# A change to a kernel

A Trainium2 kernel in Tile. Each change is traced through the code before it is run; then its result is given, and at the end why.

## The inputs

From the reference program:

~~~python
D_MODEL = 1024
BATCH = 1
SEQ = 256
DEPTH = 2
DN_HEADS = 8
DN_DK = 128
DN_DV = 128
DN_CONV = 4
DN_CHUNK = 64
SB_HEADS = 8
SB_DH = 64
SB_BLOCK = 128
D_FF = 3584
N_EXPERTS = 8
TOP_K = 2
MOE_BLOCK = 128
EPS = 1e-6
N_DENSE = (DEPTH + 1) // 2
N_MOE = DEPTH // 2
N_BRANCH = 2
DN_QK = DN_HEADS * DN_DK
DN_V = DN_HEADS * DN_DV
SB_W = SB_HEADS * SB_DH
_WIDTHS = (2 * DN_QK + DN_V, DN_V, DN_HEADS, DN_HEADS, SB_W, SB_W, SB_W, N_BRANCH * D_MODEL)
IN_COLS = sum(_WIDTHS)
SPLIT_AT = tuple(int(s) for s in np.cumsum(_WIDTHS)[:-1])
kernel_name = "hybrid_deltanet_stickbreaking_moe_adaln"
_drawn_inputs = setup_inputs
def setup_inputs(seed: int = 0) -> dict:
    key = jax.random.key(seed)
    ks = jax.random.split(key, 26)
    f32 = jnp.float32
    def nrm(k, shape, scale):
        return jax.random.normal(k, shape, f32) * scale
    L = DEPTH
    dt = jnp.exp(jax.random.uniform(ks[9], (L, DN_HEADS), f32, math.log(1e-3), math.log(1e-1)))
    return {
        "x": nrm(ks[0], (BATCH, SEQ, D_MODEL), 1.0),
        "c": nrm(ks[1], (BATCH, D_MODEL), 1.0),
        "ada_w": nrm(ks[2], (L, D_MODEL, 6 * D_MODEL), 0.5 * D_MODEL ** -0.5),
        "ada_b": nrm(ks[3], (L, 6 * D_MODEL), 0.02),
        "norm_mix": 1.0 + nrm(ks[4], (L, D_MODEL), 0.05),
        "norm_ffn": 1.0 + nrm(ks[5], (L, D_MODEL), 0.05),
        "w_in": nrm(ks[6], (L, D_MODEL, IN_COLS), D_MODEL ** -0.5),
        "conv_w": nrm(ks[7], (L, DN_CONV, 2 * DN_QK + DN_V), DN_CONV ** -0.5),
        "dn_a_log": jnp.log(jax.random.uniform(ks[8], (L, DN_HEADS), f32, 1.0, 16.0)),
        "dn_dt_bias": dt + jnp.log(-jnp.expm1(-dt)),
        "dn_out_norm": 1.0 + nrm(ks[10], (L, DN_DV), 0.05),
        "w_up_dn": nrm(ks[11], (L, DN_V, D_MODEL), DN_V ** -0.5),
        "w_up_sb": nrm(ks[12], (L, SB_W, D_MODEL), SB_W ** -0.5),
        "w_out": nrm(ks[13], (L, D_MODEL, D_MODEL), D_MODEL ** -0.5),
        "ffn_w1": nrm(ks[14], (N_DENSE, D_MODEL, D_FF), D_MODEL ** -0.5),
        "ffn_w3": nrm(ks[15], (N_DENSE, D_MODEL, D_FF), D_MODEL ** -0.5),
        "ffn_w2": nrm(ks[16], (N_DENSE, D_FF, D_MODEL), D_FF ** -0.5),
        "router_w": nrm(ks[17], (N_MOE, D_MODEL, N_EXPERTS), D_MODEL ** -0.5),
        "router_b": nrm(ks[18], (N_MOE, N_EXPERTS), 0.01),
        "moe_w1": nrm(ks[19], (N_MOE, N_EXPERTS, D_MODEL, D_FF), D_MODEL ** -0.5),
        "moe_w3": nrm(ks[20], (N_MOE, N_EXPERTS, D_MODEL, D_FF), D_MODEL ** -0.5),
        "moe_w2": nrm(ks[21], (N_MOE, N_EXPERTS, D_FF, D_MODEL), D_FF ** -0.5),
        "final_norm": 1.0 + nrm(ks[22], (D_MODEL,), 0.05),
    }
def setup_inputs(seed=0):
    import zlib
    import numpy as np
    out = dict(_drawn_inputs(seed))
    spreads = {}
    factors = {'norm_mix': 2.989, 'dn_out_norm': 5.083, 'router_b': 32.734, 'norm_ffn': 4.529}
    for name, (base, spread) in spreads.items():
        noise = np.random.default_rng([zlib.crc32(name.encode()), seed]).standard_normal(out[name].shape)
        drawn = base * np.exp(spread * noise) if base else spread * noise
        out[name] = __import__('jax').numpy.asarray(drawn.astype(out[name].dtype))
    for name, factor in factors.items():
        out[name] = (out[name] * factor).astype(out[name].dtype)
    return out
~~~

## The kernel

This version passes the check below. Parts that the changes do not touch are left out, as marked.

~~~python
from collections import deque
from contextlib import ExitStack, contextmanager
from itertools import chain
import numpy as np
import concourse.bass as bass
import concourse.tile as tile
from concourse import mybir
from concourse._compat import with_exitstack
F32 = mybir.dt.float32
F32R = mybir.dt.float32r
BF16 = mybir.dt.bfloat16
I32 = mybir.dt.int32
U32 = mybir.dt.uint32
AF = mybir.ActivationFunctionType
ALU = mybir.AluOpType
AX = mybir.AxisListType
P = 128
S = 256
D = 1024
KC = D // P
H = 8
HP = H // 2
CH = 64
NCH = S // CH
DEPTH = 2
DFF = 3584
NE = 8
SBH = 8
SBD = 64
EPS = 1e-6
NEG = -1e30
C_K, C_V, C_Z, C_BA, C_SQ, C_SK, C_SV, C_GD, C_GS = 1024, 2048, 3072, 4096, 4112, 4624, 5136, 5648, 6672
CST = {}
def constants():
    cols, at = [], 0
    def put(name, a):
        nonlocal at
        CST[name] = (at, at + a.shape[1])
        at += a.shape[1]
        cols.append(a.astype(np.float32))
    p = np.arange(P)[:, None]
    j = np.arange(P)[None, :]
    c = p % CH
    e = np.arange(CH)[None, :]
    put("ident", p == j)
    put("t64", c <= e)
    put("sl", e < c)
# ... lines 48 to 51 left out
    put("before", p < j)
    put("iota", np.broadcast_to(j, (P, P)))
    CST["kept"] = (0, at)
    tri = np.where(p < j, 0.0, NEG)
    put("mask", np.concatenate([tri, np.zeros((P, P)), tri], axis=1))
    return np.ascontiguousarray(np.concatenate(cols, axis=1))
_CST = constants()
@with_exitstack
def trunk_kernel(
    ctx: ExitStack,
    tc: tile.TileContext,
    x_in, c_in, ada_w, ada_b, norm_mix, norm_ffn, w_in, conv_w, dn_a_log, dn_dt_bias, dn_out_norm,
    w_up_dn, w_up_sb, w_out, ffn_w1, ffn_w3, ffn_w2, router_w, router_b, moe_w1, moe_w3, moe_w2,
    final_norm, cst_in, out, tap=lambda name, ap: None, stop=None,
):
    nc = tc.nc
    V, A, G, T = nc.vector, nc.scalar, nc.gpsimd, nc.tensor
    pc = ctx.enter_context(tc.tile_pool(name="pc", bufs=1))
    pw = ctx.enter_context(tc.tile_pool(name="pw", bufs=1))
    fixed = dict(raw=3, sm=28)
    phase_m = dict(hi=3, lo=3, r8=4, r4=2, f8=6, f4=6, t2=6, i2=5, s2=4)
    banks_m = dict(g=2, s=2, a=3, v=1)
    phase_f = dict(raw2=3, hi=6, lo=6, r8=2, f4=4, t2=4, t2r=4)
    phase_b = dict(raw2=2, hi=5, lo=5, r8=4, f8=1, f4=4, t2=5, t2r=4, xn=2, pe=4, pte=2)
    pools = dict(raw=pw, sm=pc)
    bufs = dict(fixed)
    uid = [0]
    def mk(tag, shape, dt=F32):
        uid[0] += 1
        import sys
        fr=sys._getframe(1)
        while fr.f_code.co_name in ('bank','sm'): fr=fr.f_back
        return pools[tag].tile(shape, dt, tag=tag, name=f"{tag}_{fr.f_code.co_name}{fr.f_lineno}_{uid[0]}", bufs=bufs[tag])
    @contextmanager
    def phase(name, tags, banks):
        with (
            tc.tile_pool(name=name, bufs=1) as pool,
            tc.tile_pool(name=name + "p", bufs=1, space=bass.MemoryType.PSUM) as pp,
        ):
            for t, n in tags.items():
                pools[t], bufs[t] = pool, n
            for t, n in banks.items():
                pools[t], bufs[t] = pp, n
            yield
        for t in tags:
            del pools[t]
    def bank(tag):
        return mk(tag, [P, 512])
    def sm(shape, dt=F32):
        n = int(np.prod(shape[1:]))
        t = mk("sm", [P, 16], dt)
        r = t[:, :n]
        if len(shape) == 3:
            r = r.rearrange("p (a b) -> p a b", b=shape[2])
        return r
    csil = pc.tile([P, KC], F32, tag="csil", name="csil")
    nc.scalar.dma_start(csil, c_in[0].rearrange("(k p) -> p k", p=P))
    A.activation(csil, csil, AF.Silu)
    kept = CST["kept"][1]
    cst = pc.tile([P, kept], F32, tag="cst", name="cst")
    nc.scalar.dma_start(cst, cst_in[:, 0:kept])
    C = {k: cst[:, a:b] for k, (a, b) in CST.items() if b <= kept}
    ident = C["ident"]
    ones = pc.tile([P, P], F32, tag="ones", name="ones")
    G.memset(ones, 1.0)
    identb = pc.tile([P, P], BF16, tag="identb", name="identb")
    maskb = pc.tile([P, 3 * P], BF16, tag="maskb", name="maskb")
    A.copy(identb, ident)
    x = pc.tile([P, 2, D], F32, tag="x", name="x")
    nc.scalar.dma_start(x, x_in[0].rearrange("(b p) d -> p b d", p=P))
    cols = [pc.tile([P, 80], F32, tag=f"cols{l}", name=f"cols{l}") for l in range(DEPTH)]
    convc = [pc.tile([P, 4, 24], F32, tag=f"conv{l}", name=f"conv{l}") for l in range(DEPTH)]
    hrow = pc.tile([P, 2, 2 * H], F32, tag="hrow", name="hrow")
# ... lines 125 to 138 left out
        ps = bank("a")
# ... lines 140 to 145 left out
    modc = [pc.tile([P, 48], F32, tag=f"mod{l}", name=f"mod{l}") for l in range(DEPTH)]
    def ada_unit(l, m, acc, q):
        raw = mk("raw", [P, 2048])
        rv = raw.rearrange("p (k n) -> p k n", n=D)
# ... lines 150 to 152 left out
        for k in range(2):
# ... lines 154 to 156 left out
            else:
                V.scalar_tensor_tensor(acc, rv[:, k, :], s, acc, ALU.mult, ALU.add)
    def ada_end(l, m, acc):
        ps = bank("a")
        for j in range(KC):
            T.matmul(ps[:, j : j + 1], acc[:, j * P : (j + 1) * P], ones[:, 0:1], start=True, stop=True)
        V.tensor_add(modc[l][:, m * KC : (m + 1) * KC], ps[:, 0:KC], cols[l][:, m * KC : (m + 1) * KC])
    ada_todo = []
    def ada_queue(l, mods):
        for m in mods:
            acc = []
            for q in range(4):
                def unit(l=l, m=m, q=q, acc=acc):
                    if q == 0:
                        acc.append(mk("f4", [P, D]))
                    ada_unit(l, m, acc[0], q)
                    if q == 3:
                        ada_end(l, m, acc[0])
                ada_todo.append(unit)
    def ada_tick(n=1):
        for _ in range(n):
            if ada_todo:
                ada_todo.pop(0)()
    awc = [pc.tile([P, 2, KC], F32, tag=f"aw{l}", name=f"aw{l}") for l in range(DEPTH)]
    def rsqrt(v, shape):
        n = int(np.prod(shape[1:]))
        y, a, b = sm([P, n]), sm([P, n]), sm([P, n])
        V.tensor_scalar(y.bitcast(I32), v.bitcast(I32), -0.5, 1597463007.0, ALU.mult, ALU.add)
        for _ in range(3):
            V.tensor_mul(a, y, y)
            V.scalar_tensor_tensor(b, a, -0.5, v, ALU.mult, ALU.mult)
            V.scalar_tensor_tensor(y, b, 1.5, y, ALU.add, ALU.mult)
        return y
    turn = [0]
    def load(src, kc, n):
        turn[0] += 1
        raw = mk("raw2" if "raw2" in pools and turn[0] % 2 else "raw", [P, 2048])
        rv = raw[:, : kc * n].rearrange("p (k n) -> p k n", n=n)
        nc.sync.dma_start(rv, src)
        return rv
    def split(part, kc, n):
        hi = mk("hi", [P, 1024], F32R)
        lo = mk("lo", [P, 1024], F32R)
        hv = hi[:, : kc * n].rearrange("p (k n) -> p k n", n=n)
        lv = lo[:, : kc * n].rearrange("p (k n) -> p k n", n=n)
        A.copy(hv, part)
        V.tensor_sub(lv, part, hv.bitcast(F32))
        return hv, lv
    pieces = deque()
    def fill(n):
        for _ in range(n):
            while pieces and next(pieces[0], pieces) is pieces:
                pieces.popleft()
    def drain(gens):
        for g in gens:
            for _ in g:
                pass
    def until(g):
        while g in pieces:
            fill(1)
    def gemm_t(src, kc, n, act, each):
        xh, xl = act
        rv = load(src.rearrange("(k p) n -> p k n", p=P), kc, n)
        for b0 in range(n // 256):
            ps = bank("g")
            pv = ps.rearrange("p (b t) -> p b t", t=S)
            for b in range(2):
                cb = 2 * b0 + b
                hv, lv = split(rv[:, :, cb * P : (cb + 1) * P], kc, P)
                for k in range(kc):
                    T.matmul(pv[:, b, :], hv[:, k, :], xh[:, k, :], start=(k == 0), stop=False)
                for k in range(kc):
                    T.matmul(pv[:, b, :], hv[:, k, :], xl[:, k, :], start=False, stop=False)
                for k in range(kc):
                    T.matmul(pv[:, b, :], lv[:, k, :], xh[:, k, :], start=False, stop=(k == kc - 1))
                if b == 0:
                    yield
            each(b0, pv)
            yield
    def gemm_n(src, act, each):
        xh, xl = act
        rv = load(src.rearrange("(k p) n -> p k n", p=P), KC, 256)
        parts = [split(rv[:, 4 * q : 4 * q + 4, :], 4, 256) for q in range(2)]
        ps = bank("g")
        pv = ps.rearrange("p (b t) -> p b t", t=256)
        for b in range(2):
            w = slice(b * P, (b + 1) * P)
            for q, (hv, lv) in enumerate(parts):
                for i in range(4):
                    k = 4 * q + i
                    T.matmul(pv[:, b, :], xh[:, k, w], hv[:, i, :], start=(k == 0), stop=False)
                    T.matmul(pv[:, b, :], xl[:, k, w], hv[:, i, :], start=False, stop=False)
                for i in range(4):
                    k = 4 * q + i
                    T.matmul(pv[:, b, :], xh[:, k, w], lv[:, i, :], start=False, stop=(k == KC - 1))
            if b == 0:
                yield
        each(pv)
        yield
    ssp = pc.tile([P, 2, 4], F32, tag="ssp", name="ssp")
    def sumsq(b, w, part):
        junk = mk("t2", [P, 512])[:, : w.stop - w.start]
        A.activation(junk, x[:, b, w], AF.Square, accum_out=ssp[:, b, part : part + 1])
    def inv_rms(parts):
        v = sm([P, 2])
        V.tensor_reduce(v, ssp[:, :, 0:parts], AX.X, ALU.add)
        V.tensor_scalar(v, v, 1.0 / D, EPS, ALU.mult, ALU.add)
        return rsqrt(v, [P, 2])
    def unit_rows(parts):
        r = inv_rms(parts)
        xn = []
        for b in range(2):
            t = mk("f4", [P, D])
            V.tensor_scalar(t, x[:, b, :], r[:, b : b + 1], None, ALU.mult)
            xn.append(t)
        return xn
    def normed(l, first, xn):
        m_sh, m_sc = (0, 1) if first else (3, 4)
        w0 = 48 if first else 56
        aw = awc[l][:, 0 if first else 1]
        V.scalar_tensor_tensor(
            aw, modc[l][:, m_sc * KC : (m_sc + 1) * KC], 1.0, cols[l][:, w0 : w0 + KC], ALU.add, ALU.mult
        )
        hh = mk("r8", [P, KC, S], F32R)
        hl = mk("r8", [P, KC, S], F32R)
        for g in range(KC // 2):
            ps = bank("a")
            pv = ps.rearrange("p (k t) -> p k t", t=S)
            for k in range(2):
                for b in range(2):
                    kc = 2 * g + k
                    T.transpose(pv[:, k, b * P : (b + 1) * P], xn[b][:, kc * P : (kc + 1) * P], ident)
            h32 = mk("t2", [P, 512]).rearrange("p (k t) -> p k t", t=S)
            affine(hh[:, 2 * g : 2 * g + 2, :], hl[:, 2 * g : 2 * g + 2, :], h32, pv, l, 0 if first else 1, m_sh, 2 * g)
        return hh, hl
    def affine(hi, lo, h32, pv, l, i, m_sh, kc0):
        for k in range(2):
            aw = awc[l][:, i, kc0 + k : kc0 + k + 1]
            sh = modc[l][:, m_sh * KC + kc0 + k : m_sh * KC + kc0 + k + 1]
            A.activation(hi[:, k, :], pv[:, k, :], AF.Identity, bias=sh, scale=aw)
            V.tensor_scalar(h32[:, k, :], pv[:, k, :], aw, sh, ALU.mult, ALU.add)
        V.tensor_sub(lo, h32, hi.bitcast(F32))
    def narrow_weights(src, n):
        raw = mk("t2", [P, 512])[:, : KC * n].rearrange("p (k n) -> p k n", n=n)
        nc.scalar.dma_start(raw, src.rearrange("(k p) n -> p k n", p=P))
        w = mk("hi", [P, 1024], F32R)
        G.memset(w.bitcast(F32), 0.0)
        wv = w.rearrange("p (k n) -> p k n", n=P)
        A.copy(wv[:, :, 0:n], raw)
        V.tensor_sub(wv[:, :, n : 2 * n], raw, wv[:, :, 0:n].bitcast(F32))
        return wv
    def narrow(wv, n, act):
        ps = bank("a")
        for i, part in enumerate(act):
            for k in range(KC):
                T.matmul(ps[:, 0:S], wv[:, k, :], part[:, k, :], start=(i == 0 and k == 0), stop=(i == 1 and k == KC - 1))
        t = mk("t2", [P, 512])
        A.copy(t[0 : 2 * n, 0:S], ps[0 : 2 * n, 0:S])
        ps = bank("a")
        for b in range(2):
            T.transpose(ps[:, 2 * n * b : 2 * n * (b + 1)], t[0 : 2 * n, b * P : (b + 1) * P], ident[0 : 2 * n, 0 : 2 * n])
        return ps[:, 0 : 4 * n].rearrange("p (b h n) -> p b n h", b=2, h=2)
    def gate_rows(l, m):
        gt = mk("f4", [P, D])
        for j in range(2):
            ps = bank("a")
            for i in range(4):
                kc = 4 * j + i
                dg = mk("t2", [P, 512])[:, :P]
                V.tensor_scalar(dg, ident, modc[l][:, m * KC + kc : m * KC + kc + 1], None, ALU.mult)
                T.matmul(ps[:, i * P : (i + 1) * P], ones, dg, start=True, stop=True)
            A.copy(gt[:, j * 512 : (j + 1) * 512], ps)
        return gt
    def mixer(l, act, wba):
        wl = w_in[l]
        ba = pc.tile([P, 2, 16], F32, tag="ba", name=f"ba{l}")
        V.tensor_reduce(ba, narrow(wba, 16, act), AX.X, ALU.add)
        bg = pc.tile([P, 2, 16], F32, tag="bg", name=f"bg{l}")
        e0, e1, e2 = sm([P, 2, H]), sm([P, 2, H]), sm([P, 2, H])
        A.activation(e0, ba[:, :, 0:H], AF.Exp, scale=-1.0)
        V.tensor_scalar(e0, e0, 1.0, None, ALU.add)
        V.reciprocal(bg[:, :, 0:H], e0)
        nega = sm([P, H])
        A.activation(nega, hrow[:, l, H : 2 * H], AF.Exp)
        V.tensor_tensor(e1, ba[:, :, H : 2 * H], hrow[:, l, 0:H].unsqueeze(1).broadcast_to([P, 2, H]), ALU.add)
        A.activation(e2, e1, AF.Abs)
        A.activation(e2, e2, AF.Exp, scale=-1.0)
        A.activation(e2, e2, AF.Ln, bias=1.0)
        V.scalar_tensor_tensor(e1, e1, 0.0, e2, ALU.max, ALU.add)
        V.scalar_tensor_tensor(
            bg[:, :, H : 2 * H], e1, -1.0, nega.unsqueeze(1).broadcast_to([P, 2, H]), ALU.mult, ALU.mult
        )
        hs = pc.tile([P, 6, HP, NCH], F32, tag="hs", name=f"hs{l}")
        pks = [bank("a")[:, 0:24].rearrange("p (k q n) -> p k q n", n=2, q=HP) for _ in range(2)]
        for n in range(NCH):
            pk = pks[n % 2]
            r = slice((n % 2) * CH, (n % 2) * CH + CH)
            for hp in range(2):
                o = slice(hp * CH, hp * CH + CH)
                bsl = bg[r, n // 2, hp : H : 2]
                gsl = bg[r, n // 2, H + hp : 2 * H : 2]
# ... lines 358 to 391 left out
        elast = pc.tile([P, NCH, H], F32, tag="elast", name=f"elast{l}")
# ... lines 393 to 395 left out
        A.activation(df, df, AF.Exp, scale=-1.0)
# ... lines 397 to 427 left out
        def natural(ct):
            ps = bank("v")
            pn = ps.rearrange("p (n d) -> p n d", d=P)
            for n in range(NCH):
                T.transpose(pn[:, n, :], ct[:, n].rearrange("p h c -> p (h c)"), ident)
            return pn
        def inv_norm(ct):
            sqr = mk("t2", [P, NCH, P])
            A.activation(sqr, ct.rearrange("p n h c -> p n (h c)"), AF.Square)
            ps = bank("s")
            for n in range(NCH):
                T.matmul(ps[:, n : n + 1], sqr[:, n, :], ones[:, 0:1], start=True, stop=True)
            v = sm([P, NCH])
            V.tensor_scalar(v, ps[:, 0:NCH], EPS, None, ALU.add)
            return rsqrt(v, [P, NCH])
# ... lines 443 to 452 left out
        def on_q(p, pv):
            ct = qT[:, p]
            conv(pv, 2 * p, ct)
            rq = inv_norm(ct)
            V.tensor_scalar(rqs[:, p], rq, float(P**-0.5), None, ALU.mult)
        def on_v(p, pv):
            ct = mk("t2", [P, NCH, 2, CH])
            conv(pv, 16 + 2 * p, ct)
            pn = natural(ct)
            V.tensor_tensor(vb[:, p], pn, beta[:, p].unsqueeze(2).broadcast_to([P, NCH, P]), ALU.mult)
# ... lines 463 to 465 left out
        def proj(base, u, each):
            yield from gemm_t(wl[:, base + 256 * u : base + 256 * u + 256], KC, 256, act, lambda _, pv: each(u, pv))
        def z_unit(u):
            yield from proj(C_Z, u, lambda u, pv: A.activation(zs[:, 2 * u : 2 * u + 2, :], pv, AF.Silu))
            ada_tick()
        def sq_unit(u):
            if u == 0:
                late["sqk"] = mk("f8", [P, 8, S])
            yield from proj(
                C_SQ, u,
                lambda u, pv: A.activation(late["sqk"][:, 2 * u : 2 * u + 2, :], pv, AF.Copy, scale=SBD**-0.5),
            )
        def sk_unit(u):
            yield from proj(C_SK, u, lambda u, pv: A.copy(late["sqk"][:, 4 + 2 * u : 6 + 2 * u, :], pv))
        def sv_unit(u):
            yield from gemm_n(wl[:, C_SV + 256 * u : C_SV + 256 * u + 256], act,
                              lambda pv: A.copy(sv[:, :, 256 * u : 256 * u + 256], pv))
# ... lines 483 to 489 left out
        def inner(f, src, dec, dst):
            pv = bank("a").rearrange("p (i e) -> p i e", e=CH)
            for i in range(8):
                q, n = 2 * f + i // NCH, i % NCH
                for hp in range(2):
                    o = slice(hp * CH, hp * CH + CH)
                    T.matmul(pv[o, i, :], kT[:, q, n, hp, :], src[:, q, n, hp, :], start=True, stop=True)
            V.tensor_tensor(dst[:, 8 * f : 8 * f + 8], pv, dec[:, 8 * f : 8 * f + 8], ALU.mult)
        def inner_q():
            for f in range(2):
                inner(f, qT, du, qk)
                for p in (2 * f, 2 * f + 1):
                    V.tensor_tensor(qT[:, p], qT[:, p], er[:, p], ALU.mult)
                    V.tensor_tensor(kn[:, p], kn[:, p], egl[:, p].unsqueeze(2).broadcast_to([P, NCH, P]), ALU.mult)
                yield
# ... lines 505 to 507 left out
        def blocks(lhsT, rhs):
            pv = bank("a").rearrange("p (i e) -> p i e", e=CH)
            for i in range(8):
                for hp in range(2):
                    o = slice(hp * CH, hp * CH + CH)
                    T.matmul(pv[o, i, :], lhsT[o, i, :], rhs[o, i, :], start=True, stop=True)
            return pv
# ... lines 515 to 589 left out
        def gs_unit(u):
            if u == 0:
                late["ms"] = mk("f8", [P, KC, S])
            yield from proj(
                C_GS, u, lambda u, pv: A.copy(late["ms"][:, 2 * u : 2 * u + 2, :], pv)
            )
            ada_tick()
        def gd_unit(u):
            if u == 0:
                late["gd"] = mk("f8", [P, KC, S])
            yield from proj(
                C_GD, u, lambda u, pv: A.activation(late["gd"][:, 2 * u : 2 * u + 2, :], pv, AF.Tanh, scale=0.5)
            )
            ada_tick()
        def up_sb_unit(u):
            def each(b0, pv):
                ms = late["ms"][:, 4 * u + 2 * b0 : 4 * u + 2 * b0 + 2, :]
                V.scalar_tensor_tensor(ms, ms, 1.0, pv, ALU.add, ALU.mult)
            yield from gemm_t(w_up_sb[l][:, 512 * u : 512 * u + 512], 4, 512, (oh, ol), each)
            ada_tick()
        def side():
            st, gs = stick(), chain.from_iterable(gs_unit(u) for u in range(4))
            for _ in st:
                yield
                if next(gs, gs) is not gs:
                    yield
            yield from gs
            for u in range(4):
                ms = late["ms"][:, 2 * u : 2 * u + 2, :]
                A.activation(ms, ms, AF.Tanh, scale=0.5)
# ... lines 620 to 624 left out
        for _ in range(6):
# ... lines 626 to 628 left out
        for _ in range(12):
# ... lines 630 to 641 left out
        for n in range(NCH):
# ... lines 643 to 669 left out
            for h in range(H):
                o = slice((h % 2) * CH, (h % 2) * CH + CH)
                T.matmul(po[o, h // 2, :], qT[:, h // 2, n, h % 2, :], st[:, h, :], start=True, stop=False)
                T.matmul(po[o, h // 2, :], qk[o, (h // 2) * NCH + n, :], vn[o, h // 2, :], start=False, stop=True)
            if n < NCH - 1:
                st = new
            sqr = mk("i2", [P, HP, P])
            A.activation(sqr, po, AF.Square)
            ss, v, s2 = sm([P, HP]), sm([P, HP]), sm([P, HP])
            V.tensor_reduce(ss, sqr, AX.X, ALU.add)
            V.tensor_mul(s2, rqs[:, :, n], rqs[:, :, n])
            V.scalar_tensor_tensor(v, ss, 1.0 / P, s2, ALU.mult, ALU.mult)
            V.tensor_scalar(v, v, EPS, None, ALU.add)
            rr = rsqrt(v, [P, HP])
            V.tensor_mul(rr, rr, rqs[:, :, n])
            on = mk("i2", [P, HP, P])
            V.tensor_tensor(on, po, rr.unsqueeze(2).broadcast_to([P, HP, P]), ALU.mult)
            fill(2)
            pT = bank("v")
            for q in range(HP):
                T.transpose(pT[:, q * P : (q + 1) * P], on[:, q, :], ident)
            of = mk("i2", [P, H, CH])
            V.scalar_tensor_tensor(
                of, pT.rearrange("p (h c) -> p h c", c=CH), cols[l][:, 64:65], zs[:, :, tw], ALU.mult, ALU.mult
            )
            A.copy(th[:, :, tw], of)
            V.tensor_sub(tl[:, :, tw], of, th[:, :, tw].bitcast(F32))
        tap(f"th{l}", th.bitcast(F32))
        fill(1000)
        drain([gd_unit(u) for u in range(4)])
        tap(f"osb{l}", oh.bitcast(F32))
        ms, gd = late["ms"], late["gd"]
        mh = mk("r8", [P, KC, S], F32R)
        ml = mk("r8", [P, KC, S], F32R)
        for u in range(4):
            def on_dn(_, pv, u=u):
                w = slice(2 * u, 2 * u + 2)
                V.scalar_tensor_tensor(gd[:, w, :], gd[:, w, :], 1.0, pv, ALU.add, ALU.mult)
                V.tensor_add(ms[:, w, :], ms[:, w, :], gd[:, w, :])
                A.activation(mh[:, w, :], ms[:, w, :], AF.Copy, scale=0.5)
                V.scalar_tensor_tensor(
                    ml[:, w, :], ms[:, w, :], 0.5, mh[:, w, :].bitcast(F32), ALU.mult, ALU.subtract
                )
            drain([gemm_t(w_up_dn[l][:, 256 * u : 256 * u + 256], KC, 256, (th, tl), on_dn)])
            ada_tick()
        tap(f"mh{l}", mh.bitcast(F32))
        gt = gate_rows(l, 2)
        for u in range(4):
            def on_out(pv, u=u):
                w = slice(256 * u, 256 * u + 256)
                t = mk("t2", [P, 2, 256])
                V.tensor_tensor(t, pv, gt[:, w].unsqueeze(1).broadcast_to([P, 2, 256]), ALU.mult)
                V.tensor_add(x[:, :, w], x[:, :, w], t)
                for b in range(2):
                    sumsq(b, w, u)
            drain([gemm_n(w_out[l][:, 256 * u : 256 * u + 256], (mh, ml), on_out)])
            ada_tick()
        tap(f"xm{l}", x)
    def ffn(l, j, act):
        gt = gate_rows(l, 5)
        acc = [[bank("a") for _ in range(2)] for _ in range(2)]
        NF = DFF // 256
        for f in range(NF):
            w = slice(256 * f, 256 * f + 256)
            sl = mk("t2", [P, 2, S])
            drain([gemm_t(ffn_w1[j][:, w], KC, 256, act, lambda _, pv: A.activation(sl, pv, AF.Silu))])
            gh = mk("t2r", [P, 512], F32R).rearrange("p (k t) -> p k t", t=S)
            gl = mk("t2r", [P, 512], F32R).rearrange("p (k t) -> p k t", t=S)
            def on3(_, pv):
                V.tensor_mul(sl, sl, pv)
                A.copy(gh, sl)
                V.tensor_sub(gl, sl, gh.bitcast(F32))
            drain([gemm_t(ffn_w3[j][:, w], KC, 256, act, on3)])
            rv = load(ffn_w2[j][w, :].rearrange("(k p) n -> p k n", p=P), 2, D)
            for k in range(2):
                hv, lv = split(rv[:, k : k + 1, :], 1, D)
                for b in range(2):
                    tw = slice(b * P, (b + 1) * P)
                    for nb in range(2):
                        nw = slice(512 * nb, 512 * nb + 512)
                        first, last = f == 0 and k == 0, f == NF - 1 and k == 1
                        T.matmul(acc[b][nb], gh[:, k, tw], hv[:, 0, nw], start=first, stop=False)
                        T.matmul(acc[b][nb], gh[:, k, tw], lv[:, 0, nw], start=False, stop=False)
                        T.matmul(acc[b][nb], gl[:, k, tw], hv[:, 0, nw], start=False, stop=last)
            ada_tick(2)
        for b in range(2):
            for nb in range(2):
                nw = slice(512 * nb, 512 * nb + 512)
                t = mk("t2", [P, 512])
                V.tensor_mul(t, acc[b][nb], gt[:, nw])
                V.tensor_add(x[:, b, nw], x[:, b, nw], t)
                sumsq(b, nw, nb)
        tap(f"xf{l}", x)
    def route(j, act, wr):
        rb = pc.tile([P, NE], F32, tag="rb", name="rb")
        nc.scalar.dma_start(rb, router_b[j : j + 1, :].partition_broadcast(P))
        rt = pc.tile([P, 6, 2, NE], F32, tag="rt", name="rt")
        lg, oa, wt, pos, tmp = (rt[:, i] for i in range(5))
        V.tensor_reduce(lg, narrow(wr, NE, act), AX.X, ALU.add)
        V.tensor_tensor(lg, lg, rb.unsqueeze(1).broadcast_to([P, 2, NE]), ALU.add)
        m8, i8 = sm([P, 2, NE]), sm([P, 2, NE], U32)
        for b in range(2):
            V.max(m8[:, b, :], lg[:, b, :])
            V.max_index(i8[:, b, :], m8[:, b, :], lg[:, b, :])
        top = sm([P, 2, 2])
        V.tensor_copy(top, i8[:, :, 0:2])
        wgt = sm([P, 2, 2])
        V.tensor_sub(wgt, m8[:, :, 0:2], m8[:, :, 0:1].broadcast_to([P, 2, 2]))
        A.activation(wgt, wgt, AF.Exp)
        den = sm([P, 2])
        V.tensor_reduce(den, wgt, AX.X, ALU.add)
        V.reciprocal(den, den)
        V.tensor_tensor(wgt, wgt, den.unsqueeze(2).broadcast_to([P, 2, 2]), ALU.mult)
        io = C["iota"][:, 0:NE]
        for b in range(2):
            V.tensor_scalar(oa[:, b, :], io, top[:, b, 0:1], None, ALU.is_equal)
            V.tensor_scalar(tmp[:, b, :], io, top[:, b, 1:2], None, ALU.is_equal)
            V.tensor_scalar(wt[:, b, :], oa[:, b, :], wgt[:, b, 0:1], None, ALU.mult)
            V.scalar_tensor_tensor(wt[:, b, :], tmp[:, b, :], wgt[:, b, 1:2], wt[:, b, :], ALU.mult, ALU.add)
        V.tensor_add(oa, oa, tmp)
        ps = bank("a")
        T.matmul(ps[:, 0:NE], C["before"], oa[:, 0, :], start=True, stop=True)
        T.matmul(ps[:, NE : 2 * NE], C["before"], oa[:, 1, :], start=True, stop=False)
        T.matmul(ps[:, NE : 2 * NE], ones, oa[:, 0, :], start=False, stop=True)
        V.tensor_copy(pos, ps[:, 0 : 2 * NE].rearrange("p (b n) -> p b n", n=NE))
        ps = bank("a")
        T.matmul(ps[:, 0:NE], ones, oa[:, 0, :], start=True, stop=False)
        T.matmul(ps[:, 0:NE], ones, oa[:, 1, :], start=False, stop=True)
        most = pc.tile([P, 1], F32, tag="most", name="most")
        mosti = pc.tile([P, 1], I32, tag="mosti", name="mosti")
        V.tensor_reduce(most, ps[:, 0:NE], AX.X, ALU.max)
        V.tensor_copy(mosti, most)
        return oa, wt, pos, mosti
    def experts(l, j, xnh, xnl, oa, wt, pos, fm, fresh):
        pes = {}
        def gather(e0):
            pe = mk("pe", [P, 2, 2, P], F32R)
            pes[e0 // 2] = pe
            for e in range(2):
                for b in range(2):
                    V.tensor_scalar(
                        pe[:, b, e, :], C["iota"], pos[:, b, e0 + e : e0 + e + 1], oa[:, b, e0 + e : e0 + e + 1],
                        ALU.is_equal, ALU.mult,
                    )
            gh = mk("r8", [P, KC, 2 * P], F32R)
            gl = mk("r8", [P, KC, 2 * P], F32R)
            for g in range(KC // 2):
                ps = bank("a")
                pv = ps.rearrange("p (k t) -> p k t", t=2 * P)
                for k in range(2):
                    kc = 2 * g + k
                    n = 0
                    for b in range(2):
                        for src in (xnh, xnl):
                            T.matmul(
                                pv[:, k, :], src[:, b, kc * P : (kc + 1) * P],
                                pe[:, b].rearrange("p e s -> p (e s)"),
                                start=(n == 0), stop=(n == 3),
                            )
# ... lines 829 to 831 left out
            return gh, gl
        def halves(src, kc, n):
            rv = load(src.rearrange("(k p) n -> p k n", p=P), kc, n)
            for i in range(2):
                yield split(rv[:, i * kc // 2 : (i + 1) * kc // 2, :], kc // 2, n)
# ... lines 837 to 847 left out
        NF = DFF // 512
        st = {}
        def begin(e):
            ps = bank("a")
            for b in range(2):
                T.matmul(
                    ps[:, S : S + 1], pes[e // 2][:, b, e % 2, :].bitcast(F32), wt[:, b, e : e + 1],
                    start=(b == 0), stop=(b == 1),
                )
            for b in range(2):
                T.transpose(ps[:, b * P : (b + 1) * P], pes[e // 2][:, b, e % 2, :].bitcast(F32), ident)
            pte = mk("pte", [P, S], F32R)
            A.copy(pte, ps[:, 0:S])
            ws = sm([P, 1])
            V.tensor_copy(ws, ps[:, S : S + 1])
            st[e] = (pte, ws, [bank("a"), bank("a")])
# ... lines 864 to 874 left out
        def turned(s1):
            pg = bank("a")
            for k in range(4):
                T.transpose(pg[:, k * P : (k + 1) * P], s1[:, k * P : (k + 1) * P], ident)
            gh = mk("t2r", [P, 512], F32R)
            gl = mk("t2r", [P, 512], F32R)
            A.copy(gh, pg)
            V.tensor_sub(gl, pg, gh.bitcast(F32))
            return gh, gl
        def down(e, f, gh, gl):
            ye = st[e][2]
            for u in range(2):
                r0 = 512 * f + 256 * u
                for i, (hv, lv) in enumerate(halves(moe_w2[j, e][r0 : r0 + 256, :], 2, D)):
                    kk = 2 * u + i
                    gs = slice(kk * P, (kk + 1) * P)
                    first, last = f == 0 and kk == 0, f == NF - 1 and kk == 3
                    for nb in range(2):
                        nw = slice(512 * nb, 512 * nb + 512)
                        T.matmul(ye[nb], gh[:, gs], hv[:, 0, nw], start=first, stop=False)
                        T.matmul(ye[nb], gl[:, gs], hv[:, 0, nw], start=False, stop=False)
                    for nb in range(2):
                        nw = slice(512 * nb, 512 * nb + 512)
                        T.matmul(ye[nb], gh[:, gs], lv[:, 0, nw], start=False, stop=last)
        def finish(e):
            pte, ws, ye = st.pop(e)
            yh = mk("f4", [P, D], F32R)
            yl = mk("f4", [P, D], F32R)
            for nb in range(2):
                nw = slice(512 * nb, 512 * nb + 512)
                A.activation(yh[:, nw], ye[nb], AF.Copy, scale=ws)
                V.scalar_tensor_tensor(yl[:, nw], ye[nb], ws, yh[:, nw].bitcast(F32), ALU.mult, ALU.subtract)
            for b in range(2):
                for nb in range(2):
                    nw = slice(512 * nb, 512 * nb + 512)
                    ps = bank("a")
                    T.matmul(ps, pte[:, b * P : (b + 1) * P], yh[:, nw], start=True, stop=False)
                    T.matmul(ps, pte[:, b * P : (b + 1) * P], yl[:, nw], start=False, stop=True)
                    if fresh and e == 0:
                        A.copy(fm[:, b, nw], ps)
                    else:
                        V.tensor_add(fm[:, b, nw], fm[:, b, nw], ps)
        gath = {0: gather(0)}
        late = None
        for e in range(NE):
            begin(e)
            for f in range(NF):
                h = hidden(e, f)
# ... lines 923 to 930 left out
                late = (e, f, s1)
                if e % 2 == 1 and f == 3 and e < NE - 1:
                    gath[(e + 1) // 2] = gather(e + 1)
        g = turned(late[2])
        down(late[0], late[1], *g)
        finish(late[0])
    def moe(l, j):
        wr = narrow_weights(router_w[j], NE)
        xn = unit_rows(4)
        act = normed(l, False, xn)
        xnh = mk("xn", [P, 2, D], F32R)
        xnl = mk("xn", [P, 2, D], F32R)
        for b in range(2):
            A.copy(xnh[:, b, :], xn[b])
            V.tensor_sub(xnl[:, b, :], xn[b], xnh[:, b, :].bitcast(F32))
        oa, wt, pos, most = route(j, act, wr)
        fm = mk("f8", [P, 2, D])
        experts(l, j, xnh, xnl, oa, wt, pos, fm, True)
        many = nc.values_load(most[0:1, 0:1], min_val=0, max_val=S)
        with tc.If(many > P):
            V.tensor_scalar(pos, pos, float(-P), None, ALU.add)
            experts(l, j, xnh, xnl, oa, wt, pos, fm, False)
        gt = gate_rows(l, 5)
        for b in range(2):
            t = mk("f4", [P, D])
            for h in range(2):
                w = slice(512 * h, 512 * h + 512)
                V.tensor_mul(t[:, w], fm[:, b, w], gt[:, w])
                V.tensor_add(x[:, b, w], x[:, b, w], t[:, w])
                sumsq(b, w, h)
    with phase("m0", phase_m, banks_m):
        setup(0)
        ada_queue(0, [1, 0])
        ada_tick(4)
        for b in range(2):
            for h in range(2):
                sumsq(b, slice(512 * h, 512 * h + 512), h)
        ada_tick(2)
        xn = unit_rows(2)
        ada_tick(2)
        wba = narrow_weights(w_in[0][:, C_BA : C_BA + 16], 16)
        act = normed(0, True, xn)
        tap("h0", act[0].bitcast(F32))
        setup(1)
        ada_queue(0, [2, 3, 4, 5])
        mixer(0, act, wba)
        ada_tick(99)
    with phase("f0", phase_f, dict(g=3, a=5)):
        ada_queue(1, range(6))
        ffn(0, 0, normed(0, False, unit_rows(4)))
        ada_tick(99)
    if stop == "l0":
        nc.sync.dma_start(out[0].rearrange("(b p) d -> p b d", p=P), x)
        return
    with phase("m1", phase_m, banks_m):
        wba = narrow_weights(w_in[1][:, C_BA : C_BA + 16], 16)
        mixer(1, normed(1, True, unit_rows(2)), wba)
    with phase("e1", phase_b, dict(g=2, a=6)):
        moe(1, 0)
        fn = mk("f4", [P, D])
        nc.scalar.dma_start(fn, final_norm.unsqueeze(0).partition_broadcast(P))
        r = inv_rms(2)
        for b in range(2):
            V.scalar_tensor_tensor(x[:, b, :], x[:, b, :], r[:, b : b + 1], fn, ALU.mult, ALU.mult)
            nc.sync.dma_start(out[0].rearrange("(b p) d -> p b d", p=P)[:, b, :], x[:, b, :])
_INS = [
    "x", "c", "ada_w", "ada_b", "norm_mix", "norm_ffn", "w_in", "conv_w", "dn_a_log", "dn_dt_bias", "dn_out_norm",
    "w_up_dn", "w_up_sb", "w_out", "ffn_w1", "ffn_w3", "ffn_w2", "router_w", "router_b", "moe_w1", "moe_w3",
    "moe_w2", "final_norm",
]
_OUTS = [((1, S, D), "float32")]
def kernel(**inputs):
# ... lines 1003 to 1006 left out
    for name in _INS:
        a = np.ascontiguousarray(inputs[name])
        arrays[f"in_{name}_dram"] = a
        args.append(nc.dram_tensor(f"in_{name}_dram", a.shape, mybir.dt.from_np(a.dtype), kind="ExternalInput").ap())
    arrays["in_cst_dram"] = _CST
    args.append(nc.dram_tensor("in_cst_dram", _CST.shape, F32, kind="ExternalInput").ap())
    for i, (shape, dtype) in enumerate(_OUTS):
        dt = mybir.dt.from_np(np.dtype(dtype))
        args.append(nc.dram_tensor(f"out_{i}_dram", shape, dt, kind="ExternalOutput").ap())
# ... lines 1016 to 1020 left out
~~~

## The check

Each version is built for the chip and then run in the instruction-level simulator with its race detector on. The run must end, and the outputs must be finite and agree with the reference within bounds. A version can fail by a data race, a semaphore race, a deadlock, NaN or inf, wrong values, a read of memory that it has not written, or a refusal by the build. The simulator fills memory that was never written with NaN and refuses most reads of bytes that still belong to an earlier tile. Tile gives a tile its slot at its first write; tiles of one tag take their slots in the order in which the code first writes them, while other ready work may be reordered; a deadlock over slots is found when the kernel is built.

## Change 1, to the kernel above

~~~diff
--- before.py
+++ after.py
@@ -68,12 +68,12 @@
     V, A, G, T = nc.vector, nc.scalar, nc.gpsimd, nc.tensor
     pc = ctx.enter_context(tc.tile_pool(name="pc", bufs=1))
     pw = ctx.enter_context(tc.tile_pool(name="pw", bufs=1))
-    fixed = dict(raw=3, sm=28)
-    phase_m = dict(hi=3, lo=3, r8=4, r4=2, f8=6, f4=6, t2=6, i2=5, s2=4)
+    fixed = dict(raw=3, hi=3, lo=3, sm=28)
+    phase_m = dict(r8=4, r4=2, f8=6, f4=6, t2=6, i2=5, s2=4)
     banks_m = dict(g=2, s=2, a=3, v=1)
-    phase_f = dict(raw2=3, hi=6, lo=6, r8=2, f4=4, t2=4, t2r=4)
-    phase_b = dict(raw2=2, hi=5, lo=5, r8=4, f8=1, f4=4, t2=5, t2r=4, xn=2, pe=4, pte=2)
-    pools = dict(raw=pw, sm=pc)
+    phase_f = dict(raw2=3, hi2=3, lo2=3, r8=2, f4=4, t2=4, t2r=4)
+    phase_b = dict(raw2=2, hi2=2, lo2=2, r8=4, f8=1, f4=4, t2=5, t2r=4, gt=1, xn=2, pe=4, pte=2)
+    pools = dict(raw=pw, hi=pw, lo=pw, sm=pc)
     bufs = dict(fixed)
     uid = [0]
     def mk(tag, shape, dt=F32):
@@ -82,6 +82,12 @@
         fr=sys._getframe(1)
         while fr.f_code.co_name in ('bank','sm'): fr=fr.f_back
         return pools[tag].tile(shape, dt, tag=tag, name=f"{tag}_{fr.f_code.co_name}{fr.f_lineno}_{uid[0]}", bufs=bufs[tag])
+    turn = {}
+    def ring(kind):
+        own = bufs[kind + "2"] if kind + "2" in pools else 0
+        i = turn.get(kind, 0)
+        turn[kind] = (i + 1) % (bufs[kind] + own)
+        return kind if i < bufs[kind] else kind + "2"
     @contextmanager
     def phase(name, tags, banks):
         with (
@@ -92,6 +98,7 @@
                 pools[t], bufs[t] = pool, n
             for t, n in banks.items():
                 pools[t], bufs[t] = pp, n
+            turn.clear()
             yield
         for t in tags:
             del pools[t]
@@ -187,16 +194,14 @@
             V.scalar_tensor_tensor(b, a, -0.5, v, ALU.mult, ALU.mult)
             V.scalar_tensor_tensor(y, b, 1.5, y, ALU.add, ALU.mult)
         return y
-    turn = [0]
     def load(src, kc, n):
-        turn[0] += 1
-        raw = mk("raw2" if "raw2" in pools and turn[0] % 2 else "raw", [P, 2048])
+        raw = mk(ring("raw"), [P, 2048])
         rv = raw[:, : kc * n].rearrange("p (k n) -> p k n", n=n)
         nc.sync.dma_start(rv, src)
         return rv
     def split(part, kc, n):
-        hi = mk("hi", [P, 1024], F32R)
-        lo = mk("lo", [P, 1024], F32R)
+        hi = mk(ring("hi"), [P, 1024], F32R)
+        lo = mk(ring("lo"), [P, 1024], F32R)
         hv = hi[:, : kc * n].rearrange("p (k n) -> p k n", n=n)
         lv = lo[:, : kc * n].rearrange("p (k n) -> p k n", n=n)
         A.copy(hv, part)
@@ -258,10 +263,18 @@
         junk = mk("t2", [P, 512])[:, : w.stop - w.start]
         A.activation(junk, x[:, b, w], AF.Square, accum_out=ssp[:, b, part : part + 1])
     def inv_rms(parts):
-        v = sm([P, 2])
+        v, y, t, h = sm([P, 2]), sm([P, 2]), sm([P, 2]), sm([P, 2])
         V.tensor_reduce(v, ssp[:, :, 0:parts], AX.X, ALU.add)
         V.tensor_scalar(v, v, 1.0 / D, EPS, ALU.mult, ALU.add)
-        return rsqrt(v, [P, 2])
+        V.tensor_scalar(y.bitcast(I32), v.bitcast(I32), -0.5, 1597463007.0, ALU.mult, ALU.add)
+        V.tensor_scalar(h, v, -0.5, None, ALU.mult)
+        cols = [slice(b, b + 1) for b in range(2)]
+        for _ in range(3):
+            for c in cols:
+                V.scalar_tensor_tensor(t[:, c], y[:, c], h[:, c], y[:, c], ALU.mult, ALU.mult)
+            for c in cols:
+                V.scalar_tensor_tensor(y[:, c], t[:, c], 1.5, y[:, c], ALU.add, ALU.mult)
+        return y
     def unit_rows(parts):
         r = inv_rms(parts)
         xn = []
@@ -270,13 +283,16 @@
             V.tensor_scalar(t, x[:, b, :], r[:, b : b + 1], None, ALU.mult)
             xn.append(t)
         return xn
-    def normed(l, first, xn):
-        m_sh, m_sc = (0, 1) if first else (3, 4)
-        w0 = 48 if first else 56
+    def scales(l, first):
+        m_sc, w0 = (1, 48) if first else (4, 56)
         aw = awc[l][:, 0 if first else 1]
         V.scalar_tensor_tensor(
             aw, modc[l][:, m_sc * KC : (m_sc + 1) * KC], 1.0, cols[l][:, w0 : w0 + KC], ALU.add, ALU.mult
         )
+        return aw
+    def normed(l, first, xn):
+        scales(l, first)
+        m_sh = 0 if first else 3
         hh = mk("r8", [P, KC, S], F32R)
         hl = mk("r8", [P, KC, S], F32R)
         for g in range(KC // 2):
@@ -299,7 +315,7 @@
     def narrow_weights(src, n):
         raw = mk("t2", [P, 512])[:, : KC * n].rearrange("p (k n) -> p k n", n=n)
         nc.scalar.dma_start(raw, src.rearrange("(k p) n -> p k n", p=P))
-        w = mk("hi", [P, 1024], F32R)
+        w = mk(ring("hi"), [P, 1024], F32R)
         G.memset(w.bitcast(F32), 0.0)
         wv = w.rearrange("p (k n) -> p k n", n=P)
         A.copy(wv[:, :, 0:n], raw)
@@ -317,17 +333,18 @@
             T.transpose(ps[:, 2 * n * b : 2 * n * (b + 1)], t[0 : 2 * n, b * P : (b + 1) * P], ident[0 : 2 * n, 0 : 2 * n])
         return ps[:, 0 : 4 * n].rearrange("p (b h n) -> p b n h", b=2, h=2)
     def gate_rows(l, m):
-        gt = mk("f4", [P, D])
+        gt = mk("gt" if "gt" in pools else "f4", [P, D])
         for j in range(2):
             ps = bank("a")
-            for i in range(4):
-                kc = 4 * j + i
-                dg = mk("t2", [P, 512])[:, :P]
-                V.tensor_scalar(dg, ident, modc[l][:, m * KC + kc : m * KC + kc + 1], None, ALU.mult)
-                T.matmul(ps[:, i * P : (i + 1) * P], ones, dg, start=True, stop=True)
+            dg = mk("t2", [P, 4, P])
+            V.tensor_tensor(
+                dg, ident.unsqueeze(1).broadcast_to([P, 4, P]),
+                modc[l][:, m * KC + 4 * j : m * KC + 4 * j + 4].unsqueeze(2).broadcast_to([P, 4, P]), ALU.mult,
+            )
+            T.matmul(ps, ones, dg.rearrange("p k n -> p (k n)"), start=True, stop=True)
             A.copy(gt[:, j * 512 : (j + 1) * 512], ps)
         return gt
-    def mixer(l, act, wba):
+    def mixer(l, act, wba, router=None):
         wl = w_in[l]
         ba = pc.tile([P, 2, 16], F32, tag="ba", name=f"ba{l}")
         V.tensor_reduce(ba, narrow(wba, 16, act), AX.X, ALU.add)
@@ -695,6 +712,7 @@
             A.copy(th[:, :, tw], of)
             V.tensor_sub(tl[:, :, tw], of, th[:, :, tw].bitcast(F32))
         tap(f"th{l}", th.bitcast(F32))
+        gt = gate_rows(l, 2)
         fill(1000)
         drain([gd_unit(u) for u in range(4)])
         tap(f"osb{l}", oh.bitcast(F32))
@@ -713,7 +731,6 @@
             drain([gemm_t(w_up_dn[l][:, 256 * u : 256 * u + 256], KC, 256, (th, tl), on_dn)])
             ada_tick()
         tap(f"mh{l}", mh.bitcast(F32))
-        gt = gate_rows(l, 2)
         for u in range(4):
             def on_out(pv, u=u):
                 w = slice(256 * u, 256 * u + 256)
@@ -722,6 +739,10 @@
                 V.tensor_add(x[:, :, w], x[:, :, w], t)
                 for b in range(2):
                     sumsq(b, w, u)
+                if router:
+                    router.columns(u)
+            if router and u == 0:
+                router.begin()
             drain([gemm_n(w_out[l][:, 256 * u : 256 * u + 256], (mh, ml), on_out)])
             ada_tick()
         tap(f"xm{l}", x)
@@ -760,33 +781,65 @@
                 V.tensor_add(x[:, b, nw], x[:, b, nw], t)
                 sumsq(b, nw, nb)
         tap(f"xf{l}", x)
-    def route(j, act, wr):
-        rb = pc.tile([P, NE], F32, tag="rb", name="rb")
-        nc.scalar.dma_start(rb, router_b[j : j + 1, :].partition_broadcast(P))
-        rt = pc.tile([P, 6, 2, NE], F32, tag="rt", name="rt")
+    rb = pc.tile([P, NE], F32, tag="rb", name="rb")
+    rw = pc.tile([P, 2, KC, NE], F32, tag="rw", name="rw")
+    rt = pc.tile([P, 6, 2, NE], F32, tag="rt", name="rt")
+    class Router:
+        def __init__(self, l, j):
+            nc.scalar.dma_start(rb, router_b[j : j + 1, :].partition_broadcast(P))
+            nc.scalar.dma_start(rw[:, 0], router_w[j].rearrange("(k p) n -> p k n", p=P))
+            self.l = l
+        def begin(self):
+            aw = scales(self.l, False)
+            V.tensor_tensor(rw[:, 1], rw[:, 0], aw.unsqueeze(2).broadcast_to([P, KC, NE]), ALU.mult)
+            ps = bank("a")
+            for k in range(KC):
+                sh = modc[self.l][:, 3 * KC + k : 3 * KC + k + 1]
+                T.matmul(ps[0:NE, 0:1], rw[:, 0, k, :], sh, start=(k == 0), stop=(k == KC - 1))
+            c, dg = sm([P, 1]), sm([P, NE])
+            V.tensor_copy(c[0:NE], ps[0:NE, 0:1])
+            V.tensor_scalar(dg[0:NE], ident[0:NE, 0:NE], c[0:NE], None, ALU.mult)
+            ps = bank("a")
+            T.matmul(ps[:, 0:NE], ones[0:NE, :], dg[0:NE], start=True, stop=True)
+            V.tensor_add(rb, rb, ps[:, 0:NE])
+            self.acc = bank("s")
+        def columns(self, g):
+            ps = bank("a")
+            pv = ps.rearrange("p (k t) -> p k t", t=S)
+            for k in range(2):
+                kc = 2 * g + k
+                for b in range(2):
+                    T.transpose(pv[:, k, b * P : (b + 1) * P], x[:, b, kc * P : (kc + 1) * P], ident)
+            xt = mk("t2", [P, 512])
+            A.copy(xt, ps)
+            for k in range(2):
+                T.matmul(
+                    self.acc[0:NE, 0:S], rw[:, 1, 2 * g + k, :], xt[:, k * S : (k + 1) * S],
+                    start=(g == 0 and k == 0), stop=(g == KC // 2 - 1 and k == 1),
+                )
+        def end(self, r):
+            t = mk("t2", [P, 512])
+            A.copy(t[0:NE, 0:S], self.acc[0:NE, 0:S])
+            ps = bank("a")
+            for b in range(2):
+                T.transpose(ps[:, b * NE : (b + 1) * NE], t[0:NE, b * P : (b + 1) * P], ident[0:NE, 0:NE])
+            for b in range(2):
+                V.scalar_tensor_tensor(
+                    rt[:, 0, b], ps[:, b * NE : (b + 1) * NE], r[:, b : b + 1], rb, ALU.mult, ALU.add
+                )
+    def route():
         lg, oa, wt, pos, tmp = (rt[:, i] for i in range(5))
-        V.tensor_reduce(lg, narrow(wr, NE, act), AX.X, ALU.add)
-        V.tensor_tensor(lg, lg, rb.unsqueeze(1).broadcast_to([P, 2, NE]), ALU.add)
         m8, i8 = sm([P, 2, NE]), sm([P, 2, NE], U32)
         for b in range(2):
             V.max(m8[:, b, :], lg[:, b, :])
             V.max_index(i8[:, b, :], m8[:, b, :], lg[:, b, :])
         top = sm([P, 2, 2])
         V.tensor_copy(top, i8[:, :, 0:2])
-        wgt = sm([P, 2, 2])
-        V.tensor_sub(wgt, m8[:, :, 0:2], m8[:, :, 0:1].broadcast_to([P, 2, 2]))
-        A.activation(wgt, wgt, AF.Exp)
-        den = sm([P, 2])
-        V.tensor_reduce(den, wgt, AX.X, ALU.add)
-        V.reciprocal(den, den)
-        V.tensor_tensor(wgt, wgt, den.unsqueeze(2).broadcast_to([P, 2, 2]), ALU.mult)
-        io = C["iota"][:, 0:NE]
-        for b in range(2):
-            V.tensor_scalar(oa[:, b, :], io, top[:, b, 0:1], None, ALU.is_equal)
-            V.tensor_scalar(tmp[:, b, :], io, top[:, b, 1:2], None, ALU.is_equal)
-            V.tensor_scalar(wt[:, b, :], oa[:, b, :], wgt[:, b, 0:1], None, ALU.mult)
-            V.scalar_tensor_tensor(wt[:, b, :], tmp[:, b, :], wgt[:, b, 1:2], wt[:, b, :], ALU.mult, ALU.add)
-        V.tensor_add(oa, oa, tmp)
+        io = C["iota"][:, 0:NE].unsqueeze(1).broadcast_to([P, 2, NE])
+        eq = sm([P, 2, NE])
+        V.tensor_tensor(eq, io, top[:, :, 0:1].broadcast_to([P, 2, NE]), ALU.is_equal)
+        V.tensor_tensor(tmp, io, top[:, :, 1:2].broadcast_to([P, 2, NE]), ALU.is_equal)
+        V.tensor_add(oa, eq, tmp)
         ps = bank("a")
         T.matmul(ps[:, 0:NE], C["before"], oa[:, 0, :], start=True, stop=True)
         T.matmul(ps[:, NE : 2 * NE], C["before"], oa[:, 1, :], start=True, stop=False)
@@ -799,6 +852,16 @@
         mosti = pc.tile([P, 1], I32, tag="mosti", name="mosti")
         V.tensor_reduce(most, ps[:, 0:NE], AX.X, ALU.max)
         V.tensor_copy(mosti, most)
+        wgt = sm([P, 2, 2])
+        V.tensor_sub(wgt, m8[:, :, 0:2], m8[:, :, 0:1].broadcast_to([P, 2, 2]))
+        A.activation(wgt, wgt, AF.Exp)
+        den = sm([P, 2])
+        V.tensor_reduce(den, wgt, AX.X, ALU.add)
+        V.reciprocal(den, den)
+        V.tensor_tensor(wgt, wgt, den.unsqueeze(2).broadcast_to([P, 2, 2]), ALU.mult)
+        V.tensor_tensor(wt, eq, wgt[:, :, 0:1].broadcast_to([P, 2, NE]), ALU.mult)
+        V.tensor_tensor(tmp, tmp, wgt[:, :, 1:2].broadcast_to([P, 2, NE]), ALU.mult)
+        V.tensor_add(wt, wt, tmp)
         return oa, wt, pos, mosti
     def experts(l, j, xnh, xnl, oa, wt, pos, fm, fresh):
         pes = {}
@@ -934,23 +997,22 @@
         g = turned(late[2])
         down(late[0], late[1], *g)
         finish(late[0])
-    def moe(l, j):
-        wr = narrow_weights(router_w[j], NE)
-        xn = unit_rows(4)
-        act = normed(l, False, xn)
+    def moe(l, j, r):
+        oa, wt, pos, most = route()
         xnh = mk("xn", [P, 2, D], F32R)
         xnl = mk("xn", [P, 2, D], F32R)
         for b in range(2):
-            A.copy(xnh[:, b, :], xn[b])
-            V.tensor_sub(xnl[:, b, :], xn[b], xnh[:, b, :].bitcast(F32))
-        oa, wt, pos, most = route(j, act, wr)
+            A.activation(xnh[:, b, :], x[:, b, :], AF.Copy, scale=r[:, b : b + 1])
+            V.scalar_tensor_tensor(
+                xnl[:, b, :], x[:, b, :], r[:, b : b + 1], xnh[:, b, :].bitcast(F32), ALU.mult, ALU.subtract
+            )
+        gt = gate_rows(l, 5)
         fm = mk("f8", [P, 2, D])
         experts(l, j, xnh, xnl, oa, wt, pos, fm, True)
         many = nc.values_load(most[0:1, 0:1], min_val=0, max_val=S)
         with tc.If(many > P):
             V.tensor_scalar(pos, pos, float(-P), None, ALU.add)
             experts(l, j, xnh, xnl, oa, wt, pos, fm, False)
-        gt = gate_rows(l, 5)
         for b in range(2):
             t = mk("f4", [P, D])
             for h in range(2):
@@ -984,9 +1046,12 @@
         return
     with phase("m1", phase_m, banks_m):
         wba = narrow_weights(w_in[1][:, C_BA : C_BA + 16], 16)
-        mixer(1, normed(1, True, unit_rows(2)), wba)
+        router = Router(1, 0)
+        mixer(1, normed(1, True, unit_rows(2)), wba, router)
+        rms = inv_rms(4)
+        router.end(rms)
     with phase("e1", phase_b, dict(g=2, a=6)):
-        moe(1, 0)
+        moe(1, 0, rms)
         fn = mk("f4", [P, D])
         nc.scalar.dma_start(fn, final_norm.unsqueeze(0).partition_broadcast(P))
         r = inv_rms(2)
~~~

### Trace

1. The hunks in order.
- `hi`/`lo` move to `pw` with 3 each; `hi2`/`lo2` and a `gt` tag are added to the later phases.
- `ring` picks a base or "2" tag, and `turn.clear()` runs at phase entry. `load`, `split` and `narrow_weights` use it.
- `inv_rms` has its own Newton loop over four `sm` tiles.
- `scales` is cut out of `normed`.
- `gate_rows` uses one `dg` and one 512-column matmul per bank. Its call in `mixer` moves ahead of `fill(1000)`.
- `Router` (tiles `rb`, `rw`, `rt`, bank `s`) replaces the normed/narrow logits.
- `route` has broadcast compares and later weights.
- `moe` builds `xnh`/`xnl` from `x` and `r`, and takes `gt` before the experts.
- The m1 phase calls `inv_rms(4)` and `router.end`.

2. Ring, first trips. In m0 neither `hi2` nor `raw2` is in `pools`, so `own` is 0 and i runs 0,1,2,0: always the base tag. In f0, i = 0,1,2 give `hi` and 3,4,5 give `hi2`, then 0 again: six slots, as before. In e1, 0,1,2 give `hi` and 3,4 give `hi2`: five, as before. After a phase, `del pools[t]` removes `hi2`, so a stale `bufs["hi2"]` is never used. `hi` is not in the phase tags, so it is not deleted. Could restarting at 0 hand out a live slot? The index picks only a tag; the slot comes from Tile at first write. `ada_unit` draws `raw` outside the ring (per `raw = mk("raw", [P, 2048])`), which shifts pacing but not ownership.

3. Space. The f0 total of these rings is unchanged. In e1 `gt` adds 4 KiB. The e1 tags come to raw 24, raw2 16, hi/lo 40, r8 32, f8 8, f4 16, t2 10, t2r 8, xn 16, pe 8, pte 2, gt 4 = 184 KiB. The printed `pc` tiles come to about 17 KiB. That is about 201 against the roughly 208 KiB usable that the Trainium skill's SBUF page gives. In m, growth is only `rw`: 2·8·8·4 = 512 bytes. If `s2` tiles are 2 KiB, the m tags are 190 KiB = 194560 bytes. Printed `pc` tiles with `rw` add 17384, giving 211944 of about 212,800, before the unprinted constants. The `s2` size and the columns in the left-out part of `constants` are not visible, so this total cannot be formed. A small risk of H remains.

4. `inv_rms`. y starts from the same bit trick and h = −0.5v. Each trip gives t = (y·h)·y = −0.5·v·y², then y = (t+1.5)·y. Three trips on columns 0 and 1 match the old `rsqrt`. Does the local `cols` hide the outer list where it is needed? The function reads no outer `cols`. `h[:, c]` and `y[:, c]` are [P,1] scalars, legal on VectorE. Dependencies between those tiny ops need a wait, and Tile emits it.

5. `gate_rows`. For j=0, dg[p,i,n] = ident[p,n]·modc[p, 8m+i]. Ones times dg gives column i·128+n = modc[n, 8m+i], the former value. The matmul writes 512 fp32, exactly one bank, one `start=True` group.

6. Moved call: is `modc[0]` module 2 complete before `gate_rows(0, 2)`? Queue [1,0] holds 8 units, spent by ticks 4+2+2. Module 2 takes the next 4 units, and each of the four `z_unit`s ends with `ada_tick()`. `zs[:, :, tw]` is read for all heads in trip n=0, so all four projections are traced by then. The last one's tick may still sit behind its final yield, but three more trips each contain `fill(2)`, and `fill` resumes `pieces[0]` and pops it when finished. The fourth tick therefore falls before the new place. For layer 1, f0 runs 14·2 = 28 ticks for 24 units.

7. Slots for the moved `gt`. It takes an `f4` in m while `stick`'s tail and the ada accumulators may still take some. Could six be held? The chunk loop is over, so `st` and `qk` have had their last reads in its two `T.matmul(po[...], ...)` calls and are releasable. `ada_queue` holds one accumulator at a time. One slot is added where the state tile has gone. `stick` is partly unseen, so its own peak is not countable. Banks: the two `a` banks are taken and copied out one after the other, and each `dg` needs one `t2`.

8. `Router` data. `rb` and `rw[:, 0]` are written by DMAs at construction. `scales(1, False)` reads modc[1] module 4, finished in f0, and writes `awc[1][:, 1]`, the bytes that the experts' affine would use. `rw[:, 1]` = W·aw. The shift product accumulates k=0..7 into ps[0:8, 0:1]: lhsT is [128,8], rhs [128,1]. `c[0:NE]` is written before it is a scalar; dg[0:8] is a diagonal; ones[0:8,:] (K=8) spreads c to 128 partitions, then it is added to `rb`. Only partitions 0:8 of `c` and `dg` are read, the ones written.

9. `columns`. `begin` is called at u=0 before `drain`, so `self.acc` exists when `on_out` first runs. u=0: x columns 0–255 are updated, then kc 0 and 1 are transposed; u=1: kc 2,3; u=3: kc 6,7. Is any transposed column changed later? Each `w` is touched once. The accumulator starts at g=0,k=0 and stops at g=3,k=1, with 8 rows × 256 columns in its own `s` bank. Other matmuls in that stretch use `g` and `a`. The Trainium skill's PSUM page says a `first_mm` clears the whole bank in its quadrant; no second group opens in this bank, so the sum survives.

10. `end`. ssp parts 0..3 come from `sumsq(b, w, u)`, hence `inv_rms(4)`. t[0:8, 0:256] is copied, two transposes give [128,8] each, and the result is ps·r + rb. That equals r·x·(aw·W) + sh·W + b, algebraically the old logits. The `scalar_tensor_tensor` has one PSUM tensor input, within the PSUM page's limit. These are fp32 products, so only rounding differs; a routing tie could flip, but nothing printed shows a narrow gap. `end` runs inside m1, so bank `s` is still open.

11. Lifetime of `rms`. It is an `sm` tile in `pc`. After its allocation come t, h, then `route`'s m8, i8, top, eq, wgt, den: eight against 28, before the last read in `xnl`. It is neither overwritten nor a source of a slot cycle.

12. `route`. eq is 16 columns, fitting [P,16]; tmp is the second one-hot; oa = eq + tmp. Later wt = eq·wgt0 + tmp·wgt1, with `tmp` changed only after `oa` and with `m8` still live. `lg` is rt[:, 0], written by `end` for both b. `pos` and `mosti` have their old code.

13. `moe`. xnh = x·r on ScalarE with `AF.Copy, scale=` a [P,1] operand, a form `finish` uses too; xnl = x·r − xnh. The pair sums to the normalised row. `gt` is written before `tc.If` and read after it; its own tag leaves `f4` to `yh`/`yl`, so no expert tile waits on it. `fm`, `pe` and the banks are as before. x is first changed after the experts.

14. Weighing. No certain fault appears. The riskiest new access is the accumulation in `self.acc` across four `on_out` calls, closed by `self.acc = bank("s")` with a single start at `g == 0 and k == 0`. What remains is the tight, unformable m-phase space with 512 more bytes, the unseen `f4` peak of `stick`, and rounding at the top-2 choice. The forecast is a pass.

Verdict before the run: it passes the check (chance of passing: 86 in 100).

### Result

The version passed the check.

## Why change 1 passed

A near version deadlocked:

~~~text
DeadlockException: Deadlock detected!
Tile f4_finish964_4036_21345 (needed by I-20139, BassTileConditionalBlock from kernel.py::1013) is waiting for a slot of tag 'f4' of pool 'e1' (bufs=4); only 1 of that tag's slots is held (by f4_gate_rows336_1586_11405), but this control-flow block can't start until as many are free as its body uses.
If the tiles on a line above must be live at the same time, raise bufs= for their tag or give some of them another tag.
  line 1081, in kernel: with tile.TileContext(nc) as tc:
~~~

From that version to this one:

~~~diff
--- before.py
+++ after.py
@@ -73,5 +73,5 @@
     banks_m = dict(g=2, s=2, a=3, v=1)
     phase_f = dict(raw2=3, hi2=3, lo2=3, r8=2, f4=4, t2=4, t2r=4)
-    phase_b = dict(raw2=2, hi2=2, lo2=2, r8=4, f8=1, f4=4, t2=5, t2r=4, xn=2, pe=4, pte=2)
+    phase_b = dict(raw2=2, hi2=2, lo2=2, r8=4, f8=1, f4=4, t2=5, t2r=4, gt=1, xn=2, pe=4, pte=2)
     pools = dict(raw=pw, hi=pw, lo=pw, sm=pc)
     bufs = dict(fixed)
@@ -334,5 +334,5 @@
         return ps[:, 0 : 4 * n].rearrange("p (b h n) -> p b n h", b=2, h=2)
     def gate_rows(l, m):
-        gt = mk("f4", [P, D])
+        gt = mk("gt" if "gt" in pools else "f4", [P, D])
         for j in range(2):
             ps = bank("a")
~~~

The place that the near version broke is `moe`. `gt = gate_rows(l, 5)` now stands before `tc.If(many > P)`, while its last read, `V.tensor_mul(t[:, w], fm[:, b, w], gt[:, w])`, comes after the block. Its slot must therefore stay held across the whole block. The second `experts` call in that block takes `yh` and `yl` from `f4` in every `finish`, 16 tiles for eight experts over four slots.

The rule comes from the message: a control-flow block "can't start until as many are free as its body uses". In the near version `gt` was itself an `f4` tile. The message names `f4_gate_rows...` as the one held slot with `bufs=4` and `f4_finish...` as the tile wanted. Three slots were free, the block needed more, and the holder is released only after the block: a cycle found at build.

Here `gt=1` in `phase_b` and `mk("gt" if "gt" in pools else "f4", [P, D])` give the tile a slot that the body never asks for, so all four `f4` slots can be free when the block starts. In the kernel before the change the call stood after the block, which protected it without a tag of its own.

On a chip. No chip run of this version is shown, and a pass in the simulator leaves that open.

The trace in hindsight. The forecast was right. Step 13 decided it: "its own tag leaves `f4` to `yh`/`yl`". It did not state the rule that a block needs all the slots for tiles first written in its body free at its start. Step 14 ranks `self.acc` as the riskiest access; the near run shows `gt` across `tc.If` was at least as delicate. The sums 184 KiB, 17384 and 211944 bytes, and the eight `sm` tiles recount correctly. One detail of step 4 is wrong: `y[:, c]` is never a scalar operand in `inv_rms`. It is a tensor input of both `scalar_tensor_tensor` calls, whose scalars are `h[:, c]` and the immediate 1.5; the values that the step derives stand. Step 1 is loose: the `gt` tag is added to `phase_b` only. Step 7 rests on left-out lines about `stick` and the state tile's tag, step 6 partly on where `z_unit` is queued, and step 3 on an assumed `s2` size. The pass settles the m-phase space, the `f4` supply there and the top-2 rounding for these inputs.

To carry over. When a change moves a tile's first write ahead of a `tc.If` and its last read stays behind the block, check whether the block's body draws on the same tag. The slots the body uses for tiles that are first written in it must all be free before the block can start.
